# A change to a kernel

A Trainium2 kernel in raw Bass. Each change is traced through the code before it is run; then its result is given, and at the end why.

## The inputs

From the reference program:

~~~python
D_MODEL = 2048
BATCH = 1
SEQ = 256
DEPTH = 1
DEC_BATCH = 8
DEC_SEQ = 4
PAST_LEN = 2048
PAGE_SIZE = 128
MIX_WIDTH = D_MODEL
GLA_WIDTH = MIX_WIDTH // 2
GLA_HEADS = 4
GLA_DV = GLA_WIDTH // GLA_HEADS
GLA_DK = GLA_DV // 2
GLA_GATE_RANK = 16
GLA_TAU = 16.0
GLA_CHUNK = 16
MOBA_WIDTH = MIX_WIDTH - GLA_WIDTH
MOBA_HEADS = 8
MOBA_DH = MOBA_WIDTH // MOBA_HEADS
MOBA_BLOCK = 256
MOBA_TOPK = 3
MOBA_QBLOCK = 16
PEER_HEADS = 8
PEER_NKEYS = 128
PEER_EXPERTS = PEER_NKEYS * PEER_NKEYS
PEER_TOPK = 16
PEER_QDIM = 128
PEER_TOKEN_BLOCK = 128
PLE_DIM = 256
RMS_EPS = 1e-6
IN_WIDTHS = (GLA_HEADS * GLA_DK, GLA_HEADS * GLA_DK, GLA_WIDTH, GLA_WIDTH, GLA_GATE_RANK,
             MOBA_WIDTH, MOBA_WIDTH, MOBA_WIDTH)
IN_TOTAL = sum(IN_WIDTHS)
kernel_name = 'hymba_gla_moba_peer_decode_step'
_drawn_inputs = setup_inputs
def setup_inputs(seed: int = 0) -> dict:
    key = jax.random.key(seed)
    ks = jax.random.split(key, 24)
    n_pages = PAST_LEN // PAGE_SIZE
    n_used = DEC_BATCH * n_pages
    n_phys = n_used + (n_used + 3) // 4
    D = D_MODEL
    gla_k = GLA_HEADS * GLA_DK
    def nrm(k, shape, s=1.0):
        return s * jax.random.normal(k, shape, jnp.float32)
    return {
        'x_prompt': nrm(ks[0], (BATCH, SEQ, D)),
        'x_sample': nrm(ks[1], (DEC_BATCH, DEC_SEQ, D)),
        'cache_k': nrm(ks[2], (DEPTH, n_phys, PAGE_SIZE, MOBA_HEADS, MOBA_DH)),
        'cache_v': nrm(ks[3], (DEPTH, n_phys, PAGE_SIZE, MOBA_HEADS, MOBA_DH)),
        'state_gla': nrm(ks[4], (DEPTH, DEC_BATCH, GLA_HEADS, GLA_DK, GLA_DV)),
        'page_table': jax.random.permutation(ks[5], n_phys)[:n_used].reshape(DEC_BATCH, n_pages).astype(jnp.int32),
        'p_prompt': nrm(ks[6], (DEPTH, BATCH, SEQ, PLE_DIM)),
        'p_sample': nrm(ks[7], (DEPTH, DEC_BATCH, DEC_SEQ, PLE_DIM)),
        'g_mix': 1.0 + nrm(ks[8], (DEPTH, D), 0.1),
        'w_in': nrm(ks[9], (DEPTH, D, IN_TOTAL), D ** -0.5),
        'w_gate_up': nrm(ks[10], (DEPTH, GLA_GATE_RANK, gla_k), GLA_GATE_RANK ** -0.5),
        'b_gate': nrm(ks[11], (DEPTH, gla_k), 0.1),
        'g_gla_out': 1.0 + nrm(ks[12], (DEPTH, GLA_DV), 0.1),
        'w_out': nrm(ks[13], (DEPTH, MIX_WIDTH, D), MIX_WIDTH ** -0.5),
        'g_ffn': 1.0 + nrm(ks[14], (DEPTH, D), 0.1),
        'w_peer_q': nrm(ks[15], (DEPTH, D, PEER_HEADS * PEER_QDIM), D ** -0.5),
        'peer_sub_keys': nrm(ks[16], (DEPTH, PEER_HEADS, 2, PEER_NKEYS, PEER_QDIM // 2), (PEER_QDIM // 2) ** -0.5),
        'peer_u': nrm(ks[17], (DEPTH, PEER_EXPERTS, D), D ** -0.5),
        'peer_v': nrm(ks[18], (DEPTH, PEER_EXPERTS, D), PEER_HEADS ** -0.5),
        'w_ple_gate': nrm(ks[19], (DEPTH, D, D), D ** -0.5),
        'w_ple_proj': nrm(ks[20], (DEPTH, PLE_DIM, D), PLE_DIM ** -0.5),
        'g_final': 1.0 + nrm(ks[21], (D,), 0.1),
    }
def setup_inputs(seed=0):
    import zlib
    import numpy as np
    out = dict(_drawn_inputs(seed))
    spreads = {}
    factors = {}
    for name, (base, spread) in spreads.items():
        noise = np.random.default_rng([zlib.crc32(name.encode()), seed]).standard_normal(out[name].shape)
        drawn = base * np.exp(spread * noise) if base else spread * noise
        out[name] = __import__('jax').numpy.asarray(drawn.astype(out[name].dtype))
    for name, factor in factors.items():
        out[name] = (out[name] * factor).astype(out[name].dtype)
    return out
~~~

## The kernel

This version passes the check below. Parts that the changes do not touch are left out, as marked.

~~~python
from contextlib import ExitStack
import numpy as np
import concourse.bass as bass
from concourse import mybir
F32 = mybir.dt.float32
I32 = mybir.dt.int32
U32 = mybir.dt.uint32
ALU = mybir.AluOpType
ACT = mybir.ActivationFunctionType
AX = mybir.AxisListType
P = 128
D = 2048
KT = D // P
# ... lines 14 to 16 left out
N = T + TS
# ... lines 18 to 20 left out
GH, GDK, GDV = 4, 128, 256
MH, DH = 8, 128
RANK = 16
PH, PK, PKEYS = 8, 16, 128
# ... lines 25 to 31 left out
QG, KG, RG, VG, QM, KM, VM = 0, 4, 8, 16, 24, 32, 40
OT = VG
NIN = 48
NMO = 24
NGL = NIN - NMO
LATE_TILES = 6
NOUT, NPQ, NPLE = 16, 8, 16
SLOTS = 4
WT = KT * P
WS = WT + KT * RANK
# ... lines 42 to 53 left out
class Link:
    def __init__(self, eng, sem):
        self.eng, self.sem, self.n, self.turn, self.per = eng, sem, 0, None, 0
    def count(self):
        return self.n if self.turn is None else self.turn * self.per + self.n
    def __call__(self, ins):
        self.n += 1
        ins.then_inc(self.sem, 1)
        self.eng.wait_ge(self.sem, self.count())
# ... lines 63 to 68 left out
def program(nc, A, O):
    ctx = ExitStack()
    with ctx:
        def sb(name, shape, dt=F32):
            return ctx.enter_context(nc.sbuf_tensor(name, shape, dt))
        def sem(name):
            return ctx.enter_context(nc.semaphore(name))
        xT = sb("xT", [P, KT, N])
        aT = sb("aT", [P, KT, N])
        wring = sb("wring", [P, SLOTS, WS])
        big = sb("big", [P, 28160])
# ... lines 80 to 84 left out
        rstd = sb("rstd", [P, N])
        gmix = sb("gmix", [P, KT])
        gffn = sb("gffn", [P, KT])
# ... lines 88 to 96 left out
        proj = big[:, 0:NIN * N].rearrange("p (j n) -> p j n", n=N)
        vnat = big[:, NIN * N:NIN * N + 3 * D].rearrange("p (t c) -> p t c", c=D)
        kept = ([vnat[:, t, i * 512:(i + 1) * 512] for t in range(3) for i in range(2)] +
                [subk[:, :, :].rearrange("p h k -> p (h k)")[:, i * 512:(i + 1) * 512] for i in range(2)])
        flatx = xT[:, :, :].rearrange("p k n -> p (k n)")
        flata = aT[:, :, :].rearrange("p k n -> p (k n)")
        chunk = [r[:, i * GH * N:(i + 1) * GH * N].rearrange("p (h n) -> p h n", n=N)
                 for r in (flatx, flata) for i in range(4)]
        cumb, dist_e, eq, ek = chunk[0:4]
        late23 = wring[:, 2:SLOTS, :].rearrange("p s w -> p (s w)")
        qs, ks = (late23[:, i * GH * N:(i + 1) * GH * N].rearrange("p (h n) -> p h n", n=N) for i in range(2))
# ... lines 108 to 111 left out
        gsp = st[:, 1024:2048]
# ... lines 113 to 126 left out
        kend = kflat[:, 4096:4096 + 3 * 512].rearrange("p (t c) -> p t c", c=512)
        kendT = kflat[:, 5632:5632 + GH * N].rearrange("p (h n) -> p h n", n=N)
        pprobT = [kflat[:, 6784 + i * 384:7168 + i * 384] for i in range(2)]
        late = flatx[:, GH * N:]
# ... lines 131 to 161 left out
        qpT = big[:, 2 * D:2 * D + PH * N].rearrange("p (h n) -> p h n", n=N)
        wflat = wring[:, :, :].rearrange("p s w -> p (s w)")
# ... lines 164 to 188 left out
        r0 += 32
        posf = big[:, r0:r0 + 32].rearrange("p (s k) -> p s k", k=16)
        r0 += 32
        exf = big[:, r0:r0 + 48].rearrange("p (s k) -> p s k", k=16)
        r0 += 48
# ... lines 194 to 199 stand in the diff
        late0, late1 = (wflat[:, 2 * WS + k * D:2 * WS + (k + 1) * D] for k in range(2))
        pnat = [late0, st[:, 0:D]]
        ynat = [cnat[:, 0, :], late1]
        passing = [late0, st[:, 0:D], late1]
        homes = [passing[p % 3] for p in range(8)] + [uring[(NU - UR + i) % UR] for i in range(UR)] + [cnat[:, 2, :]]
        again = [vring2[(NU - VR + i) % VR] for i in range(VR)]
        assert len(homes) == KT and len(again) == TRANSIENT
        home_of = {j: (again + homes[TRANSIENT:])[p] for p, j in enumerate(GATE_ORDER)}
        emb = big[:, 0:KT * T].rearrange("p (t j n) -> p j t n", t=2, n=P)
        embt = big[:, 0:KT * T].rearrange("p (t c) -> p t c", t=2)
# ... lines 210 to 213 left out
        sqa = rstd[:, 0:T]
# ... lines 215 to 219 left out
        raw = kflat[:, 0:KT * N].rearrange("p (k n) -> p k n", n=N)
        wz = kflat[:, KT * N:KT * N + KT * ZW].rearrange("p (k r) -> p k r", r=ZW)
        zT = st[:, 0:N]
        wgu = st[:, 512:1024]
        ps = ctx.enter_context(nc.psum_tensor("ps", [P, 8, 512], F32))
        epsc = small[:, 20:21]
        def sems(text):
            return [sem(n) for n in text.split()]
        subk_in = sem("subk_in")
        const_in, x_again, late_in, ple_in = sems("const_in x_again late_in ple_in")
        x_in = [sem(f"x_in{q}") for q in range(4)]
        sums_done, attn_in, gproj_free, gbank_free = sems("sums_done attn_in gproj_free gbank_free")
        gproj_in = [sem(f"gproj_in{j}") for j in range(2)]
        snat_out, snat_mm = sems("snat_out snat_mm")
        w_in = [sem(f"w_in{k}") for k in range(SLOTS)]
        w_slots_free = sem("w_slots_free")
        banks_free = sem("banks_free")
        ones_set, eps_set, gmix_in, raw_set = sems("ones_set eps_set gmix_in raw_set")
        squares, sum_sq, roots, normed, y_ready = sems("squares sum_sq roots normed y_ready")
# ... lines 239 to 244 left out
        og_mm, og_out, gs_mm, gs_out = sems("og_mm og_out gs_mm gs_out")
        state_in = [sem(f"state_in{i}") for i in range(2)]
# ... lines 247 to 250 left out
        k_in = [sem(f"k_in{i}") for i in range(4)]
        v_in = [sem(f"v_in{i}") for i in range(3)]
# ... lines 253 to 258 left out
        query_mm, query_out, score_mm, score_out, cn_mm, cn_out = sems("query_mm query_out score_mm score_out cn_mm cn_out")
        u_in = [sem(f"u_in{k}") for k in range(UR)]
        vt_in = [sem(f"vt_in{k}") for k in range(VR)]
        top_done, exp_done, late_idx, u_read, gelu_done, coef_done = sems("top_done exp_done late_idx u_read gelu_done coef_done")
        diag_set, pe_units, yn_out, yt_mm, yt_out = sems("diag_set pe_units yn_out yt_mm yt_out")
        sig_done, gate_done, el_done, sqr_done, ssq_mm, tile_mm = sems("sig_done gate_done el_done sqr_done ssq_mm tile_mm")
        pass_in = [sem(f"pass_in{k}") for k in range(3)]
        wple_in = ([(pass_in[p % 3], 16 * (p // 3 + 1)) for p in range(8)] +
                   [(w_in[k], (NMO + NOUT) // SLOTS * 16 + (64 if k < 2 else 0) + 16) for k in range(SLOTS)] +
                   [(x_in[k], 32) for k in range(4)])
# ... lines 269 to 274 stand in the diff
        block = ctx.enter_context(nc.Block())
        TT = [(0, P), (P, P), (T, TS)]
        NG = NPG // 4
        vbank = (0, 1, 2, 3, 0, 1, 4, 5, 3, 0, 4, 5)
        gbank = [(3, 0)[n % 2] for n in range(NGL - LATE_TILES)] + [2] * LATE_TILES
        place = [n if n < 8 else VG + n - 8 if n < 16 else RG + n - 16 for n in range(NGL)]
        W_OUT, W_PQ = NMO // SLOTS, (NMO + NOUT) // SLOTS
# ... lines 282 to 294 left out
        def _(sp):
            consts = ((ident[:, :], A["ident"]), (masks[:, :, :], A["masks"]),
                      (gffn[:, :], A["g_ffn"]), (gfin[:, :], A["g_fin"]),
# ... lines 298 to 301 left out
            for k in range(SLOTS):
                sp.dma_start(wring[:, k, 0:WT], A["w_in"][k + NIN - NMO, :, :]).then_inc(w_in[k], 16)
            for dst, src in consts:
                sp.dma_start(dst, src).then_inc(const_in, 16)
            def weights(turn, width, src, first):
                for k in range(SLOTS):
                    sp.wait_ge(w_slots_free, (turn + first) * SLOTS + k + 1)
                    sp.dma_start(wring[:, k, 0:width], src[bass.ds(turn * SLOTS + k, 1), :, :]
                                 .rearrange("a p w -> p (a w)")).then_inc(w_in[k], 16)
            def k_pages(group, ring):
                for pg in range(4):
                    page = sp.value_load(pages[0:1, bass.ds(group * 4 + pg, 1)], min_val=0, max_val=n_pages - 1)
                    sp.dma_start(kpage[ring * 4 + pg],
                                 A["kT"][bass.ds(page, 1), :, :].rearrange("a p c -> p (a c)")).then_inc(k_in[ring], 16)
            def v_pages(group):
# ... lines 317 to 322 left out
                for pg in range(4):
                    page = sp.value_load(pages[0:1, group * 4 + pg:group * 4 + pg + 1], min_val=0, max_val=n_pages - 1)
                    sp.dma_start(vpage[(group % 3) * 4 + pg],
                                 A["v"][bass.ds(page, 1), :, :].rearrange("a p c -> p (a c)")).then_inc(v_in[group % 3], 16)
            def gla_weights(n):
# ... lines 328 to 331 left out
                sp.dma_start(wring[:, n % 2, 0:WT], A["w_in"][n, :, :]).then_inc(gproj_in[n % 2], 16)
            def moba_weights(i, k):
                sp.wait_ge(w_slots_free, i * SLOTS + k + 1)
                sp.dma_start(wring[:, k, 0:WT], A["w_in"][bass.ds(i * SLOTS + k + NIN - NMO, 1), :, :]
# ... lines 336 to 375 left out
            for t, (lo, n) in enumerate(TT):
                sp.dma_start(O["v_new"][lo:lo + n, :], vnat[0:n, t, 1024:2048]).then_inc(kv_stored, 16)
            sp.dma_start(O["k_new"], proj[:, KM:KM + MH, :]).then_inc(kv_stored, 16)
# ... lines 379 to 391 left out
            for k in range(SLOTS):
# ... lines 393 to 399 left out
                sp.dma_start(wring[:, k, 0:WT], A["w_out"][k, :, :]).then_inc(w_in[k], 16)
            sp.wait_ge(kv_stored, 16 * 4)
            sp.wait_ge(og_done, 8)
            sp.dma_start(xT[:, :, :], A["xT"]).then_inc(x_again, 16)
            with sp.Fori(1, NOUT // SLOTS) as i:
                weights(i, WT, A["w_out"], W_OUT)
            for h in range(NPQ):
                if h < 2:
                    sp.wait_ge(w_slots_free, NMO + NOUT + h + 1)
                else:
                    sp.wait_ge(query_mm, h - 1)
                sp.dma_start(wring[:, h % 2, 0:WT], A["w_pq"][h, :, :]).then_inc(w_in[h % 2], 16)
                if h == 1:
                    sp.wait_ge(gs_out, 1)
                    sp.dma_start(O["s_prompt"], gsp).then_inc(kv_stored, 16)
# ... lines 415 to 442 left out
        def _(pool):
            pool.memset(ones[:, :], 1.0).then_inc(ones_set, 1)
            def state_load(b, par):
                pool.dma_start(gstate[par], A["s0"][bass.ds(b, 1), :, :].rearrange("a p c -> p (a c)")).then_inc(state_in[par], 16)
            def state_store(b, par):
                pool.wait_ge(state_new, b + 1)
                then_plain(pool)
                pool.dma_start(O["s_new"][bass.ds(b, 1), :, :].rearrange("a p c -> p (a c)"), gstate[par]).then_inc(state_out, 16)
# ... lines 451 to 462 left out
            def gather_u(j):
# ... lines 464 to 470 left out
                pool.indirect_dma_start(uring[j % UR], None, A["u"],
                                        bass.IndirectOffsetOnAxis(ap=eidx[:, j:j + 1], axis=0)).then_inc(u_in[j % UR], 16)
            def gather_v(j):
                before = j - VR
                if before >= 0:
                    pool.wait_ge(pe_units, before + 1)
# ... lines 477 to 482 stand in the diff
                if j == 1:
                    pool.wait_ge(query_mm, NPQ)
                if j == 3:
                    pool.wait_ge(cn_mm, 12)
                gather_u(j + LAG)
# ... lines 488 to 497 left out
        def _(act):
            own = Link(act, act_own)
            for q in range(4):
                act.dma_start(xT[:, 4 * q:4 * q + 4, :], A["xT"][:, 4 * q:4 * q + 4, :]).then_inc(x_in[q], 16)
            def root(n):
                act.wait_ge(sum_sq, n)
                act.activation(rstd[:, :], ps[:, 7, 0:N], ACT.Sqrt, bias=epsc, scale=1.0 / D).then_inc(roots, 1)
            def copy_out(i, first, dst):
                for k in range(SLOTS):
                    act.wait_ge(w_slots_free, (i + first) * SLOTS + k + 1 + SLOTS)
                    act.activation(dst[:, bass.ds(i * SLOTS + k, 1), :].rearrange("p a n -> p (a n)"), ps[:, k, 0:N],
                                   ACT.Copy).then_inc(banks_free, 1)
            def value_out(m):
# ... lines 511 to 513 left out
                act.activation(vnat[0:n, t, (2 * (m < 6) + q) * 512:(2 * (m < 6) + q + 1) * 512], ps[0:n, vbank[m], :], ACT.Copy).then_inc(vt_out, 1)
            act.wait_ge(eps_set, 1)
            act.activation(small[:, 22:23], epsc, ACT.Square)
            for q in range(4):
                act.wait_ge(x_in[q], 16)
                act.activation(sq1[:, 4 * q:4 * q + 4, :], xT[:, 4 * q:4 * q + 4, :], ACT.Square).then_inc(squares, 1)
            root(1)
            act.wait_ge(z_done, 1)
            act.activation(zT, ps[:, 6, 0:N], ACT.Copy).then_inc(z_out, 1)
            act.wait_ge(const_in, 16 * NCONST)
            act.wait_ge(gate_mm, 1)
            for h in range(GH):
                act.activation(eq[:, h, :], ps[:, 4 + h, 0:N],
                               ACT.Identity, bias=bgate[:, h:h + 1]).then_inc(gate_out, 1)
            act.wait_ge(gate_out, GH)
# ... lines 529 to 531 left out
            act.wait_ge(banks_free, 2 * SLOTS)
            with act.Fori(1, NMO // SLOTS) as i:
                copy_out(i, 0, proj[:, NIN - NMO:NIN, :])
            for m in range(6):
                value_out(m)
            def gla_out(n):
                act.wait_ge(gproj_free, n + 1)
                act.activation(proj[:, place[n], :], ps[:, gbank[n], 0:N], ACT.Copy).then_inc(gbank_free, 1)
# ... lines 540 to 543 left out
            def probabilities_out(b):
                act.wait_ge(pT_mm, b + 1)
                act.activation(sprobT, ps[:, 4, :], ACT.Copy).then_inc(pT_out, 1)
                act.activation(sownT, ps[0:TS, 5, 0:TS], ACT.Copy).then_inc(pT_out, 1)
# ... lines 548 to 567 left out
            def prompt_exps(h):
# ... lines 569 to 571 left out
                act.activation(pbias[s], pdist, ACT.Copy, scale=2.0 ** (-8.0 * (h + 1) / MH)).then_inc(pb_done, 1)
# ... lines 573 to 576 left out
            def prompt_copies(h):
                act.wait_ge(pt_mm, h + 1)
                act.activation(pprobT[h % 2], ps[:, 7, 0:384], ACT.Copy).then_inc(pt_out, 1)
                act.wait_ge(po_mm, h + 1)
                act.activation(proj[:, OT + 8 + h, 0:T], ps[:, 7, 0:T], ACT.Copy).then_inc(po_out, 1)
            act.wait_ge(late_in, 32)
            for m in range(len(LEVELS) + 1):
                decays(m)
                if m == 0:
                    for t, (lo, n) in enumerate(TT):
                        act.wait_ge(kend_t, t + 1)
                        act.activation(kend[0:n, t, :], ps[0:n, 4 + t, :], ACT.Copy).then_inc(kend_out, 1)
# ... lines 589 to 595 left out
            act.activation(proj[:, RG:RG + 8, :], proj[:, RG:RG + 8, :], ACT.Silu).then_inc(silu_done, 1)
            for h in range(GH):
                act.wait_ge(og_out, 2 * h + 2)
                act.activation(osq[:, 2 * h:2 * h + 2, :], proj[:, OT + 2 * h:OT + 2 * h + 2, :], ACT.Square).then_inc(og_sq, 1)
            for h in range(GH):
# ... lines 601 to 609 stand in the diff
            def scores_copied(h):
                act.wait_ge(score_mm, h + 1)
                for hf in range(2):
                    act.activation(scores01[:, h, :, hf, :], ps[:, 2 + 2 * (h % 2) + hf, 0:2 * P].rearrange("p (t k) -> p t k", k=P),
                                   ACT.Copy).then_inc(score_out, 1)
            def turned(t):
                for q in range(4):
                    act.wait_ge(cn_mm, 4 * t + q + 1)
                    act.activation(cnat[:, t, q * 512:(q + 1) * 512], ps[:, 4 + q, :], ACT.Copy).then_inc(cn_out, 1)
            def exponentials(head):
                c = slice(head * PK, (head + 1) * PK)
                act.wait_ge(top_done, tops.index(head) + 1)
                act.activation(weight[:, c], topv[:, c], ACT.Exp, bias=negm[:, head:head + 1],
                               accum_out=rsum[:, head:head + 1]).then_inc(exp_done, 1)
            def gelu(turn_):
# ... lines 625 to 632 stand in the diff
                if h >= 2:
                    scores_copied(h - 1)
                if h == 3:
                    exponentials(0)
                if h == 6:
# ... lines 638 to 642 left out
            for q in range(4):
                act.wait_ge(score_mm, PH + q + 1)
                act.activation(scores2[:, q // 2, 4 * (q % 2):4 * (q % 2) + 4].rearrange("p a k -> p (a k)"), ps[:, q, :], ACT.Copy).then_inc(score_out, 1)
            turned(2)
            def embedding_out(m):
                act.wait_ge(emb_mm, m + 1)
                if m < 4:
                    act.activation(cnat[:, 0, m * 512:(m + 1) * 512], ps[:, 1 + m % 3, :], ACT.Copy).then_inc(emb_out, 1)
                elif m == 4:
                    act.activation(embs, ps[:, 1 + m % 3, :], ACT.Copy).then_inc(emb_out, 1)
                else:
                    act.wait_ge(u_read, 2 * P)
                    act.activation(cnat[:, 1, (m - 5) * 512:(m - 4) * 512], ps[:, 1 + m % 3, :], ACT.Copy).then_inc(emb_out, 1)
            def diagonals(a, b):
                for j in range(a, b):
# ... lines 658 to 661 left out
                    act.activation(diag[:, j % 4, 0:n], token[:, :], ACT.Copy, scale=coef[:, j:j + 1]).then_inc(diag_set, 1)
                    if j - 2 in EMB_AT[:-1]:
                        embedding_out(EMB_AT.index(j - 2))
            def natural_out(t):
                act.wait_ge(pe_units, (t + 1) * P)
                for c in range(4):
                    act.activation(ynat[t][:, c * 512:(c + 1) * 512], ps[:, 4 * t + c, :], ACT.Copy).then_inc(yn_out, 1)
# ... lines 669 to 702 left out
            act.activation(rstd[:, 0:T], ps[:, 3, 0:T], ACT.Sqrt, bias=epsc, scale=1.0 / D).then_inc(roots, 1)
# ... lines 704 to 706 left out
            act.activation(hs, ps[:, 0, :], ACT.Copy).then_inc(sample_step, 1)
            act.wait_ge(sample_step, HST_MM)
            act.activation(hsT, ps[:, 1, :], ACT.Copy).then_inc(sample_step, 1)
# ... lines 710 to 716 left out
        def _(pe):
            for s_, n in ((w_slots_free, SLOTS), (banks_free, SLOTS), (kept_in, 2),
                          (gbank_free, 2)):
                pe.sem_inc(s_, n)
            def sum_squares(n):
                pe.wait_ge(sq_added, n)
                pe.matmul(ps[:, 7, 0:N], ones[:, :], rstd[:, :], start=True, stop=True).then_inc(sum_sq, 1)
            def tiles(i, first, rhs, normed_first=None):
                for k in range(SLOTS):
                    pe.wait_ge(w_in[k], (i + first + 1) * 16)
                    pe.wait_ge(banks_free, (i + first) * SLOTS + k + 1)
                    for kt in range(KT):
                        if k == 0 and normed_first is not None:
                            pe.wait_ge(normed, normed_first + kt + 1)
# ... lines 731 to 744 left out
            pe.wait_ge(normed, KT)
# ... lines 746 to 765 left out
            def half_tile(i, k, half):
                if not half:
                    pe.wait_ge(w_in[k], (i + 1) * 16)
                    pe.wait_ge(banks_free, i * SLOTS + k + 1)
# ... lines 770 to 773 left out
            pe.wait_ge(gate_out, GH)
# ... lines 775 to 787 left out
            pe.wait_ge(banks_free, SLOTS + NMO)
# ... lines 789 to 904 left out
            def level(m):
# ... lines 906 to 910 left out
                else:
                    for t in range(2):
                        for h in range(GH):
                            mm = pe.matmul(ps[:, t, h * P:(h + 1) * P], k_[:, h, t * P:(t + 1) * P],
                                           q_[:, h, t * P:(t + 1) * P], start=True, stop=True)
                if m <= 2:
                    for h in range(GH):
                        mm = pe.matmul(ps[0:TS, 2, h * TS:(h + 1) * TS], k_[:, h, T:N], q_[:, h, T:N], start=True, stop=True)
                mm.then_inc(lev_mm, 1)
            def request_state(b):
# ... lines 921 to 924 left out
                for h in range(GH):
                    pe.matmul(ps[h * TS:(h + 1) * TS, 3, 0:GDV], qeb[b % 2][:, h * TS:(h + 1) * TS], gstate[b % 2][:, h * GDV:(h + 1) * GDV],
                              start=(b == 0), stop=(b == DB - 1), tile_position=(0, h * TS), skip_group_check=True)
                for h in range(GH):
                    mm = pe.matmul(ps[:, 4 + h // 2, (h % 2) * GDV:(h % 2 + 1) * GDV], kend[0:TS, 2, h * P:(h + 1) * P],
                                   vb[b % 2][:, h * GDV:(h + 1) * GDV], start=True, stop=True)
                mm.then_inc(state_mm, 1)
            def prompt_scores(h):
                if h:
                    pe.wait_ge(pq_s, h)
                pe.matmul(ps[:, 6, 0:P], proj[:, QM + h, 0:P], proj[:, KM + h, 0:P], start=True, stop=True)
                pe.matmul(ps[:, 6, P:3 * P], proj[:, QM + h, P:T], proj[:, KM + h, 0:T], start=True, stop=True).then_inc(pq_mm, 1)
            def prompt_values(h):
# ... lines 938 to 945 left out
                v0, v1 = (vnat[:, t, 1024 + h * DH:1024 + (h + 1) * DH] for t in range(2))
# ... lines 947 to 952 left out
            for t, (lo, n) in enumerate(TT):
                for h in range(GH):
# ... lines 955 to 975 left out
            for j in range(8):
# ... lines 977 to 980 left out
                v0, v1, v2 = (vnat[0:n, t, h * GDV + c * P:h * GDV + (c + 1) * P] for t, (_, n) in enumerate(TT))
# ... lines 982 to 986 left out
            for h in range(GH):
# ... lines 988 to 993 left out
            def out_half(k, half):
                for kt in range(8 * half, 8 * half + 8):
                    if not half:
                        pe.wait_ge(og_done, kt + 1)
                    mm = pe.matmul(ps[:, k, 0:N], wring[:, k, kt * P:(kt + 1) * P], proj[:, OT + kt, :], start=(kt == 8), stop=(kt == 7))
                if not half:
                    mm.then_inc(w_slots_free, 1)
            for k in range(SLOTS):
                pe.wait_ge(w_in[k], (W_OUT + 1) * 16)
                pe.wait_ge(banks_free, W_OUT * SLOTS + k + 1)
                out_half(k, 1)
            for k in range(SLOTS):
# ... lines 1006 to 1025 stand in the diff
                if h == 1:
                    pe.wait_ge(cn_out, 4)
                if h >= 2:
                    pe.wait_ge(score_out, 2 * h - 2)
                for t in range(2):
                    for hf in range(2):
                        rows = slice(64 * hf, 64 * hf + 64)
                        mm = pe.matmul(ps[:, 2 + 2 * (h % 2) + hf, t * P:(t + 1) * P], qpT[rows, h, t * P:(t + 1) * P],
                                       subk[rows, h, :], start=True, stop=True)
                mm.then_inc(score_mm, 1)
            def sample_scores():
                pe.wait_ge(score_out, 2 * PH)
                for q in range(4):
                    for f in range(4):
                        h, hf = 4 * (q % 2) + f, q // 2
                        rows = slice(64 * hf, 64 * hf + 64)
                        for c in range(4):
                            mm = pe.matmul(ps[c * TS:(c + 1) * TS, q, f * P:(f + 1) * P], qpT[rows, h, T:N], subk[rows, h, :],
                                           start=True, stop=True, tile_position=(64 * hf, c * TS), skip_group_check=True)
                    mm.then_inc(score_mm, 1)
            def turn_normed(t):
                lo, n = TT[t]
                for q in range(4):
# ... lines 1049 to 1052 left out
                    for f in range(4):
                        kt = 4 * q + f
                        if t < 2:
                            mm = pe.transpose(ps[:, 4 + q, f * P:(f + 1) * P], aT[:, kt, lo:lo + n], ident[:, :])
                        else:
                            for c in range(4):
                                mm = pe.matmul(ps[c * TS:(c + 1) * TS, 4 + q, f * P:(f + 1) * P], aT[:, kt, T:N], ident[:, :],
                                               start=True, stop=True, tile_position=(0, c * TS), skip_group_check=True)
                    mm.then_inc(cn_mm, 1)
# ... lines 1062 to 1067 stand in the diff
                if h >= 2:
                    head_scores(h - 1)
            head_scores(NPQ - 1)
            turn_normed(1)
            sample_scores()
# ... lines 1073 to 1094 left out
            def back(t):
                pe.wait_ge(yn_out, 4 * t + 4)
                for kt in range(KT):
# ... lines 1098 to 1108 left out
            def sample_residual():
                pe.wait_ge(yt_out, 1)
                for f in range(4):
                    for c in range(4):
                        pe.matmul(ps[c * TS:(c + 1) * TS, 0, f * P:(f + 1) * P], xT[:, 4 * c + f, T:N], ident[:, :],
# ... lines 1114 to 1122 left out
            def gate_tile(j):
# ... lines 1124 to 1126 left out
                for kt in range(KT):
                    mm = pe.matmul(ps[:, 4 + j % 4, 0:T], homes[j][:, kt * P:(kt + 1) * P], xT[:, kt, 0:T], start=(kt == 0), stop=(kt == KT - 1))
# ... lines 1129 to 1153 left out
            for f in range(4):
# ... lines 1155 to 1157 left out
                for kt in range(KT):
# ... lines 1159 to 1166 left out
        def _(dve):
            own = Link(dve, dve_own)
            dve.memset(epsc, EPS).then_inc(eps_set, 1)
            def normalise(n, src, dst, gain, then):
                dve.wait_ge(roots, n)
                own(dve.reciprocal(rstd[:, :], rstd[:, :]))
                for kt in range(KT):
                    dve.scalar_tensor_tensor(out=dst[:, kt, :], in0=src[:, kt, :], scalar=gain[:, kt:kt + 1],
                                             in1=rstd[:, :], op0=ALU.mult, op1=ALU.mult).then_inc(then, 1)
# ... lines 1176 to 1179 left out
            for kt in range(KT):
                if kt % 4 == 0:
                    dve.wait_ge(x_in[kt // 4], 16)
                dve.tensor_scalar(raw[:, kt, :], xT[:, kt, :], gmix[:, kt:kt + 1], None, ALU.mult).then_inc(raw_set, 1)
# ... lines 1184 to 1190 left out
            for k in range(SLOTS):
                dve.wait_ge(w_slots_free, SLOTS + k + 1)
                dve.tensor_tensor(proj[:, NIN - NMO + k, :], ps[:, k, 0:N], rstd[:, :], ALU.mult).then_inc(banks_free, 1)
            dve.wait_ge(gate_out, GH)
# ... lines 1195 to 1212 left out
            def queries(b):
                dve.tensor_copy(qpad.rearrange("p (h x) -> p h x", x=TS + TQ)[:, :, 0:TQ],
                                proj[:, QM:QM + MH, bass.ds(T + b * TQ, TQ)]).then_inc(qp_done, 1)
            def keep_scores(b):
# ... lines 1217 to 1219 left out
                dve.scalar_tensor_tensor(out=kept[b], in0=bank, scalar=SCALE, in1=sbias, op0=ALU.mult, op1=ALU.add).then_inc(kept_in, 1)
            def attended(b):
# ... lines 1222 to 1225 left out
                for c in range(2):
                    dve.scalar_tensor_tensor(out=so[:, c * 512:(c + 1) * 512].rearrange("p (h k) -> p h k", k=DH),
                                             in0=ps[:, 6 + c, :].rearrange("p (h k) -> p h k", k=DH), scalar=small[:, 18:19],
                                             in1=ofhead[:, 4 * c:4 * c + 4].rearrange("p (h o) -> p h o", o=1).broadcast_to([P, 4, DH]),
                                             op0=ALU.mult, op1=ALU.mult).then_inc(so_out, 1)
            def softmax(b):
# ... lines 1232 to 1248 left out
                dve.tensor_scalar(sel, sel, -1.0, -NEG, ALU.add, ALU.mult).then_inc(sel_in, 1)
# ... lines 1250 to 1255 left out
                dve.tensor_scalar(negmax, negmax, ownmax, -1.0, ALU.max, ALU.mult).then_inc(top_in, 1)
# ... lines 1257 to 1262 left out
                dve.reciprocal(small[:, 18:19], ps[:, 2, 0:1]).then_inc(rden_done, 1)
            dve.wait_ge(banks_free, 3 * SLOTS)
# ... lines 1265 to 1275 left out
            dve.tensor_copy(proj[:, OT + 8:OT + 16, T:N], ps[:, 2, 0:MH * TS].rearrange("p (h t) -> p h t", t=TS)).then_inc(sot_out, 1)
# ... lines 1277 to 1282 left out
            dve.tensor_scalar(proj[:, QG:QG + 4, :], proj[:, QG:QG + 4, :], float(GDK) ** -0.5, None, ALU.mult).then_inc(lev_in, 1)
# ... lines 1284 to 1292 left out
            def decayed(m):
# ... lines 1294 to 1296 left out
                dve.tensor_tensor(ks[:, :, 0:n], proj[:, KG:KG + 4, 0:n], ek[:, :, 0:n], ALU.mult).then_inc(lev_in, 1)
                dve.wait_ge(lev_in, m + 2)
            def add_level(m):
# ... lines 1300 to 1308 left out
                for c, n, w, to, tmp in parts:
                    mk = mask[0:n, 0:w].rearrange("p (o t) -> p o t", o=1).broadcast_to([n, GH, w])
                    ins = dve.tensor_tensor(v(tmp if m else to, w), v(ps[0:n, c, 0:GH * w], w), mk, ALU.mult)
# ... lines 1312 to 1317 left out
            def own_values(b):
                dve.tensor_scalar(vb[b % 2], vnat[0:TS, 2, 0:1024], tokb[:, b:b + 1], None, ALU.mult)
                dve.tensor_tensor(qeb[b % 2].rearrange("p (h t) -> p h t", t=TS), qe[:, :, :],
                                  ofrequest[:, b * TS:(b + 1) * TS].rearrange("p (o t) -> p o t", o=1).broadcast_to([P, GH, TS]),
                                  ALU.mult).then_inc(vb_done, 1)
            def request_state(b):
                dve.wait_ge(state_mm, b + 1)
                for h in range(GH):
                    s_ = gstate[b % 2][:, h * GDV:(h + 1) * GDV]
                    ins = dve.scalar_tensor_tensor(out=s_, in0=s_, scalar=ebend[:, h, b:b + 1],
                                                   in1=ps[:, 4 + h // 2, (h % 2) * GDV:(h % 2 + 1) * GDV], op0=ALU.mult, op1=ALU.add)
                ins.then_inc(state_new, 1)
            def prompt_scores(h):
# ... lines 1331 to 1335 left out
                own(dve.scalar_tensor_tensor(out=pprob[s], in0=ps[:, 6, 0:384], scalar=SCALE, in1=pbias[s], op0=ALU.mult, op1=ALU.add))
                dve.tensor_reduce(small[:, 4 * s:4 * s + 1], pprob[s][:, 0:P], AX.X, ALU.max, negate=True)
                dve.tensor_reduce(small[:, 4 * s + 1:4 * s + 2], pprob[s][:, P:3 * P], AX.X, ALU.max, negate=True).then_inc(pq_s, 1)
            def prompt_probabilities(h):
                s = h % 2
                dve.wait_ge(pe_done, 2 * h + 2)
                own(dve.reciprocal(small[:, 8 + 4 * s:10 + 4 * s], small[:, 8 + 4 * s:10 + 4 * s]))
                dve.tensor_scalar(pprob[s][:, 0:P], pprob[s][:, 0:P], small[:, 8 + 4 * s:9 + 4 * s], None, ALU.mult)
                dve.tensor_scalar(pprob[s][:, P:3 * P], pprob[s][:, P:3 * P], small[:, 9 + 4 * s:10 + 4 * s], None, ALU.mult).then_inc(pp_done, 1)
# ... lines 1345 to 1347 left out
            own(dve.tensor_tensor(qe[:, :, :], qe[:, :, :], proj[:, QG:QG + 4, T:N], ALU.mult))
            dve.tensor_tensor(kendT, kendT, proj[:, KG:KG + 4, :], ALU.mult).then_inc(kend_in, 1)
# ... lines 1350 to 1362 left out
            dve.tensor_copy(snat, ps[:, 3, 0:GDV]).then_inc(snat_out, 1)
# ... lines 1364 to 1366 left out
            for c in range(2):
                ins = dve.tensor_copy(proj[:, OT + c:OT + 8:2, T:N], ps[:, 3, 256 + c * P:256 + (c + 1) * P].rearrange("p (h t) -> p h t", t=TS))
            own(ins)
            for j in range(8):
                o_, b_ = proj[:, OT + j, :], ps[:, 4 + j % 2, 0:N]
# ... lines 1372 to 1377 left out
            for h in range(GH):
                dve.wait_ge(og_rt, h + 1)
                own(dve.reciprocal(ek[:, h, :], ek[:, h, :]))
                for j in (2 * h, 2 * h + 1):
                    ins = dve.scalar_tensor_tensor(out=proj[:, OT + j, :], in0=proj[:, OT + j, :], scalar=ggla[:, j % 2:j % 2 + 1],
                                                   in1=ek[:, h, :], op0=ALU.mult, op1=ALU.mult)
                own(ins)
                for j in (2 * h, 2 * h + 1):
                    dve.tensor_tensor(proj[:, OT + j, :], proj[:, OT + j, :], proj[:, RG + j, :], ALU.mult).then_inc(og_done, 1)
# ... lines 1387 to 1390 left out
            own(dve.memset(rstd[:, :], 0.0))
            with dve.Fori(0, NOUT // SLOTS) as i:
                own.enter(i, 2 * SLOTS)
                for k in range(SLOTS):
                    dve.wait_ge(w_slots_free, (i + W_OUT) * SLOTS + k + 1 + SLOTS)
# ... lines 1396 to 1405 stand in the diff
                    for l, x in enumerate(lists):
                        ins = dve.max(values[l][:, at], x)
                    own(ins)
                    then_plain(dve)
                    for l, x in enumerate(lists):
# ... lines 1411 to 1424 left out
            def top_pairs(head):
# ... lines 1426 to 1433 left out
                dve.tensor_scalar(negm[:, head:head + 1], top1[:, 0:1], -1.0, None, ALU.mult)
# ... lines 1435 to 1440 left out
                for s in range(2):
                    ins = dve.tensor_tensor(onehot[:, s], onehot[:, s], halff[:, s].rearrange("p (o i) -> p o i", o=1).broadcast_to([P, 16, 16]), ALU.mult)
                own(ins)
                own(dve.tensor_reduce(exf[:, 0:2], onehot, AX.X, ALU.add))
                own(dve.scalar_tensor_tensor(out=exf[:, 2], in0=exf[:, 0], scalar=float(PKEYS), in1=exf[:, 1], op0=ALU.mult, op1=ALU.add))
                dve.tensor_copy(eidx[:, column:column + PK], exf[:, 2]).then_inc(top_done, 1)
            def weights_of(head):
                c = slice(head * PK, (head + 1) * PK)
                dve.wait_ge(exp_done, exps.index(head) + 1)
                own(dve.reciprocal(rsum[:, head:head + 1], rsum[:, head:head + 1]))
                own(dve.tensor_scalar(weight[:, c], weight[:, c], rsum[:, head:head + 1], None, ALU.mult))
            def coefficients(turn_):
                c = slice(turn_ * UNITS, (turn_ + 1) * UNITS)
                dve.wait_ge(gelu_done, turn_ + 1)
                dve.tensor_tensor(coef[:, c], weight[:, c], ghid[:, c], ALU.mult).then_inc(coef_done, 1)
            def dots(a, b):
                for j in range(a, b):
# ... lines 1458 to 1460 left out
                    dve.tensor_tensor_reduce(prod, uring[j % UR], cnat[:, tile_of(j), :], 1.0, 0.0, ALU.mult, ALU.add,
# ... lines 1462 to 1467 left out
            def add_back(t):
                lo, n = TT[t]
                dve.wait_ge(yt_mm, t + 1)
                for q in range(4):
                    x_ = xT[:, 4 * q:4 * q + 4, lo:lo + n]
                    ins = dve.tensor_tensor(x_, x_, ps[:, 4 * (t % 2) + q, :].rearrange("p (k n) -> p k n", n=P)[:, :, 0:n], ALU.add)
                ins.then_inc(yt_out, 1)
# ... lines 1475 to 1480 stand in the diff
                more, rest = i + 1 < heads, 1 <= i <= PH
                if i + 1 < PH:
                    dve.wait_ge(score_out, 2 * i + 4)
                dots(j0, j0 + 2)
                if more:
# ... lines 1486 to 1508 left out
            def gated(j):
# ... lines 1510 to 1513 left out
                dve.tensor_tensor(e_, e_, pairs(gate[j % 2]), ALU.mult).then_inc(gate_done, 1)
                dve.wait_ge(gate_done, j + 1)
                dve.tensor_tensor(e_, e_, pairs(xT[:, GATE_ORDER[j], 0:T]), ALU.add).then_inc(el_done, 1)
# ... lines 1517 to 1550 left out
            dve.wait_ge(roots, 3)
            own(dve.reciprocal(rstd[:, 0:T], rstd[:, 0:T]))
            for j in range(NPLE):
                dve.scalar_tensor_tensor(out=emb[:, j, :, :], in0=emb[:, j, :, :], scalar=gfin[:, j:j + 1], in1=pairs(rstd[:, 0:T]),
                                         op0=ALU.mult, op1=ALU.mult).then_inc(y_ready, 1)
            dve.wait_ge(sample_step, HST_MM)
            dve.wait_ge(sample_step, GATES_OUT)
            own(dve.tensor_tensor(gates, gates, embs, ALU.mult))
            dve.tensor_tensor(hs, hs, gates, ALU.add).then_inc(sample_step, 1)
            dve.wait_ge(sample_step, SS_OUT)
            own(dve.reciprocal(ssum, ssum))
            dve.scalar_tensor_tensor(out=hs, in0=hs, scalar=ssum, in1=gfins, op0=ALU.mult, op1=ALU.mult).then_inc(sample_step, 1)
# ... lines 1563 to 1580 left out
    own = [np.where((tok // TQ == b) & (tok % TQ <= row_q), row_slope * (tok % TQ - row_q), NEG) for b in range(DB)]
# ... lines 1582 to 1647 left out
~~~

## The check

Each version is built for the chip and then run in the instruction-level simulator with its race detector on. The run must end, and the outputs must be finite and agree with the reference within bounds. A version can fail by a data race, a semaphore race, a deadlock, NaN or inf, wrong values, a read of memory that it has not written, or a refusal by the build. The simulator fills memory that was never written with NaN and refuses most reads of bytes that still belong to an earlier tile. The race detector takes semaphore waits and drains, with what follows from them, as order. Queue order serves between TensorE's matmuls and transposes, except in the row-tile case below; on another engine it does not order a compute instruction's write after an earlier compute instruction's read, whatever the distance. It also counts as data races, when nothing orders them, two engines on one PSUM bank and 32-partition quadrant, reads included; two matmuls from different row tiles of one tiling mode into one bank and quadrant; and two Pool instructions in which different Q7 cores both read or both write the same 16 partitions, the cores being counted from each operand's start partition. A wait on an engine's compute instruction covers its earlier compute instructions. Most reads of SBUF or PSUM bytes last written under another tensor's name are refused, padding included.

## Change 1, to the kernel above

~~~diff
--- before.py
+++ after.py
@@ -194,6 +194,7 @@
         iota16 = big[:, r0:r0 + 16]
         assert r0 + 16 <= 28160
         sq1 = proj[:, 0:KT, :]
+        rawh = proj[:, KM:KM + KT, :]
         sqt = st[:, 0:N]
         assert 2 * D + 512 <= 2 * WS
         pleT = masks[:, :, :].rearrange("p m t -> p (m t)")[:, 0:PLE // P * N].rearrange("p (k n) -> p k n", n=N)
@@ -269,6 +270,7 @@
         again_in = [sem(f"again_in{k}") for k in range(3)] + gproj_in
         again_at = [16] * 3 + [NGL // 2 * 16 + 16] * 2
         sq_summed = sem("sq_summed")
+        rawh_set = sem("rawh_set")
         sample_step = sem("sample_step")
         dve_own, act_own, stored, kv_stored, waits_over = sems("dve_own act_own stored kv_stored waits_over")
         HS_OUT, HST_MM, HST_OUT, GATES_MM, GATES_OUT, HS_NEW, HS_SQ, SS_MM, SS_OUT, YS_READY = range(1, 11)
@@ -477,6 +479,7 @@
                 then_plain(pool)
                 pool.indirect_dma_start(vring2[j % VR], None, A["vt"],
                                         bass.IndirectOffsetOnAxis(ap=eidx[:, j:j + 1], axis=0)).then_inc(vt_in[j % VR], 16)
+            pool.wait_ge(gs_mm, 1)
             for j in range(LAG):
                 gather_u(j)
             for j in range(EVEN):
@@ -601,9 +604,6 @@
                 act.wait_ge(og_ssum, h + 1)
                 act.activation(ek[:, h, :], ps[:, 6 + h % 2, 0:N], ACT.Sqrt, bias=epsc, scale=1.0 / GDV).then_inc(og_rt, 1)
             root(2)
-            act.wait_ge(gs_mm, 1)
-            own(act.activation(gsp[:, 0:512], ps[:, 4, :], ACT.Copy))
-            act.activation(gsp[:, 512:1024], ps[:, 5, :], ACT.Copy).then_inc(gs_out, 1)
             def query_copied(h):
                 act.wait_ge(query_mm, h + 1)
                 act.activation(qpT[:, h, :], ps[:, h % 2, 0:N], ACT.Copy).then_inc(query_out, 1)
@@ -625,8 +625,10 @@
                 c = slice(turn_ * UNITS, (turn_ + 1) * UNITS)
                 act.wait_ge(u_read, (turn_ + 1) * UNITS)
                 act.activation(ghid[:, c], hid[:, c], ACT.Gelu).then_inc(gelu_done, 1)
-            query_copied(0)
             scores_copied(0)
+            act.wait_ge(gs_mm, 1)
+            own(act.activation(gsp[:, 0:512], ps[:, 4, :], ACT.Copy))
+            act.activation(gsp[:, 512:1024], ps[:, 5, :], ACT.Copy).then_inc(gs_out, 1)
             turned(0)
             for h in range(1, NPQ):
                 query_copied(h)
@@ -1006,20 +1008,25 @@
                 out_half(k, 0)
             with pe.Fori(1, NOUT // SLOTS) as i:
                 tiles(i, W_OUT, proj[:, OT:OT + KT, :])
-            sum_squares(2)
-            for h in range(GH):
-                for t in range(2):
-                    mm = pe.matmul(ps[:, 4 + h // 2, (h % 2) * GDV:(h % 2 + 1) * GDV], kend[:, t, h * P:(h + 1) * P],
-                                   vnat[:, t, h * GDV:(h + 1) * GDV], start=(t == 0), stop=(t == 1))
-            mm.then_inc(gs_mm, 1)
+            def prompt_state():
+                for h in range(GH):
+                    for t in range(2):
+                        mm = pe.matmul(ps[:, 4 + h // 2, (h % 2) * GDV:(h % 2 + 1) * GDV], kend[:, t, h * P:(h + 1) * P],
+                                       vnat[:, t, h * GDV:(h + 1) * GDV], start=(t == 0), stop=(t == 1))
+                mm.then_inc(gs_mm, 1)
             def query_tile(h):
                 pe.wait_ge(w_in[h % 2], (NMO + NOUT) // SLOTS * 16 + (h // 2 + 1) * 16)
                 if h >= 2:
                     pe.wait_ge(query_out, h - 1)
+                if h == 0:
+                    pe.wait_ge(banks_free, (W_OUT + NOUT // SLOTS) * SLOTS + 1)
                 for kt in range(KT):
                     if h == 0:
-                        pe.wait_ge(normed, KT + kt + 1)
-                    mm = pe.matmul(ps[:, h % 2, 0:N], wring[:, h % 2, kt * P:(kt + 1) * P], aT[:, kt, :], start=(kt == 0), stop=(kt == KT - 1))
+                        pe.wait_ge(rawh_set, kt + 1)
+                    mm = pe.matmul(ps[:, h % 2, 0:N], wring[:, h % 2, kt * P:(kt + 1) * P], (aT if h else rawh)[:, kt, :],
+                                   start=(kt == 0), stop=(kt == KT - 1))
+                    if h == 0 and kt == KT - 3:
+                        sum_squares(2)
                 mm.then_inc(query_mm, 1)
             def head_scores(h):
                 pe.wait_ge(query_out, h + 1)
@@ -1062,6 +1069,9 @@
             pe.wait_ge(subk_in, 16)
             query_tile(0)
             head_scores(0)
+            prompt_state()
+            pe.wait_ge(normed, 2 * KT)
+            pe.wait_ge(gs_out, 1)
             turn_normed(0)
             for h in range(1, NPQ):
                 query_tile(h)
@@ -1396,10 +1406,21 @@
                     x_ = xT[:, bass.ds(i * SLOTS + k, 1), :].rearrange("p a n -> p (a n)")
                     dve.tensor_tensor(x_, x_, ps[:, k, 0:N], ALU.add).then_inc(banks_free, 1)
                     dve.wait_ge(banks_free, (i + W_OUT) * SLOTS + k + 1 + SLOTS)
+                    dve.tensor_scalar(rawh[:, bass.ds(i * SLOTS + k, 1), :].rearrange("p a n -> p (a n)"), x_,
+                                      gffn[:, bass.ds(i * SLOTS + k, 1)], None, ALU.mult).then_inc(rawh_set, 1)
                     add_square(x_)
                 own.leave(NOUT // SLOTS)
             dve.sem_inc(sq_added, 1)
-            normalise(2, xT, aT, gffn, normed)
+            dve.wait_ge(roots, 2)
+            own(dve.reciprocal(rstd[:, :], rstd[:, :]))
+            def normed_by(a, b):
+                for kt in range(a, b):
+                    dve.scalar_tensor_tensor(out=aT[:, kt, :], in0=xT[:, kt, :], scalar=gffn[:, kt:kt + 1],
+                                             in1=rstd[:, :], op0=ALU.mult, op1=ALU.mult).then_inc(normed, 1)
+            normed_by(0, 5)
+            dve.wait_ge(query_mm, 1)
+            dve.tensor_tensor(qpT[:, 0, :], ps[:, 0, 0:N], rstd[:, :], ALU.mult).then_inc(query_out, 1)
+            normed_by(5, 9)
             def top16(lists, values, index):
                 for r in range(2):
                     at = slice(8 * r, 8 * r + 8)
@@ -1475,6 +1496,8 @@
             dve.wait_ge(score_out, 2)
             top_lists(0)
             top_pairs(0)
+            normed_by(9, KT)
+            dve.wait_ge(gs_mm, 1)
             dve.wait_ge(cn_out, 4)
             for i in range(heads):
                 j0 = i * PK
~~~

### Trace

1. The hunks in order.
 - `rawh`: view of `big`, `proj` tiles KM=32 to 47.
 - `rawh_set`: one new semaphore.
 - Pool: `wait_ge(gs_mm, 1)` before the first gathers.
 - ACT: the two `gsp` copies (banks 4, 5) move from after `root(2)` to after `scores_copied(0)`; `query_copied(0)` goes.
 - PE: the state matmuls become `prompt_state()`, called later. `sum_squares(2)` moves inside `query_tile(0)`, which now reads `rawh` and waits on `banks_free` and `rawh_set`.
 - PE call site: `prompt_state()`, then waits on `normed` and `gs_out` before `turn_normed(0)`.
 - DVE loop: `rawh` write through `gffn`.
 - DVE after it: `normalise(2)` split 0–5, 5–9, 9–16, with head 0's query scaled from bank 0 and `query_out` raised.
 - DVE: wait on `gs_mm` before `cn_out`.

2. Bounds of `rawh`. N = 256+32 = 288. Tiles 32 to 47 are `big` columns 9216 to 13823; `vnat` starts at 48*288 = 13824. The output projection reads OT=16 to 31, columns 4608 to 9215. There is no overlap with either.

3. Do old readers of tiles 32–47 still run when `rawh` is written? The k_new store reads KM tiles. SP waits `kv_stored` 64 (three v_new plus one k_new) before loading xT again under `x_again`. The DVE adds into that xT; its wait on the reload is in the left-out lines 1387–1390, but the passing add already needs it. PE reads of `proj[:, KM+h]` come before the output matmuls, whose `w_slots_free` the DVE waits on, and a wait on an engine's compute instruction covers its earlier compute instructions. Those readers are finished.

4. Loop trips. For i=0, k=0 the DVE adds, waits `banks_free` (0+6)*4+0+1+4 = 29, then writes tile 0 and raises `rawh_set` to 1. For i=2, k=1, tile 9 gives 10. For i=3, k=3, tile 15 gives 16. PE waits kt+1, so each tile is written before its read, and the x_ read follows its own completion wait. `gffn` is ordered by ACT's `const_in` wait and then `gate_out`, on which the DVE waits. It is a [P, 1] fp32 scalar with one SBUF tensor input, legal for VectorE. Its offset depends on the loop register; the Trainium skill does not say how a builder treats that, so no refusal is inferred. The added instruction raises no `dve_own`, so `own.enter(i, 2 * SLOTS)` keeps its count.

5. Bank 0 reuse. Is the last output tile in bank 0 evacuated before `query_tile(0)`? That is tile 24+12 = 36, numbered from zero; it brings `banks_free` to 4+37 = 41. The new wait is (6+4)*4+1 = 41. Equal. Banks 2 and 3, written by `head_scores(0)`, were last tiles 38 and 39; PE has by then seen `rawh_set` 16, issued after both adds completed. Bank 1 for head 1 is also covered.

6. `sum_squares(2)` sits at kt == 13 inside the bank 0 accumulation. It writes bank 7. The Trainium skill's PSUM page limits a first matmul's clearing of written bits to its own bank and quadrants, so bank 0's partial sum survives; kt 14 and 15 go on adding. Its wait, `sq_added` 2, is met by the DVE's increment after the loop, which needs nothing from the query tile.

7. Arithmetic of head 0. `rawh` is x times gain; the matmul sums over features, and rstd depends only on the token column. Multiplying bank 0 by `rstd` [P, N], equal on all partitions through the ones matmul, gives the same query. The reciprocal goes through `own`, so the later read is not stale. The operands are one PSUM and one SBUF input with fp32 out, legal. The target is columns 4096 to 4383, under tile 16 at 4608; it touches RG tiles 14 and 15, whose last shown reads raised `og_done`, which PE waited on before matmuls the DVE later waited for.

8. Can `query_out` be met by different increments? Value 1 comes from the DVE. ACT's first increment is for head 1, after `query_mm` 2, and PE issues that tile only after `head_scores(0)` waited on value 1. The increments are chained. `query_tile(2)` waits `query_out` 1, so its bank 0 write follows the DVE read.

9. Deadlock trace.
 - DVE waits `roots` 2; ACT waits `sum_sq` 2; PE reaches it with `rawh_set` 14, already raised.
 - DVE does five normed tiles and waits `query_mm` 1; PE finishes tile 0. DVE raises `query_out`; PE runs `head_scores(0)` then `prompt_state()`, raising `gs_mm`, then waits `normed` 32.
 - ACT copies scores at `score_mm` 1, then waits `gs_mm`, copies the state and raises `gs_out`.
 - DVE has normed 9, waits `score_out` 2, runs the first lists and pairs, then norms 7 more: 16+5+4+7 = 32. Its `gs_mm` wait is already satisfiable.
 - PE goes on, ACT turns, `cn_out` reaches 4. No cycle is printed.

10. SP waits `gs_out` at h == 1, before weights h=2. Does PE need anything after that wait before `gs_mm`? It needs `w_in` 0, loaded at h=0, and `subk_in`. The subk load is left out. The passing code needed it before `query_tile(0)`, while SP at h=2 waits `query_mm` 1, so an SP load must precede h=2. A place directly behind the store would stall, but no printed line puts it there.

11. Banks 4, 5 and 7. `prompt_state` writes 4 and 5 after their `og` users; ACT copies them, and `turn_normed(0)` waits `gs_out`. Bank 7 is read by root(2), which the `roots` and `normed` waits put before the new transposes. No two engines meet there.

12. Longer life of `kend` and `vnat`. PE now reads them after `head_scores(0)`. Writers that could come earlier include Pool gathers, held by `gs_mm`; `cnat`, behind `cn_mm`; `prod` in dots, behind the new DVE wait; and `scores01` plus the first top lists, which may run beside `prompt_state`. The offsets of the last two are in the left-out lines 164 to 188. The aT tiles were already normalised beside these matmuls in the passing version, whose DVE had only `roots` to wait for, and ACT's reordered copies touch only `gsp`. Nothing printed shows an overlap, though this stays the open place.

13. Remaining reads: `aT` for heads 1 and up and for `turn_normed` follow `normed` 32. xT is not altered until `add_back`. Gathers that may overwrite `rawh` follow `gs_mm`, which follows its last PE read.

14. Weighing: every printed wait has a source and every count agrees. The riskiest new access is the late `kend`/`vnat` read, closed for gathers by `pool.wait_ge(gs_mm, 1)` and for later DVE work by `dve.wait_ge(gs_mm, 1)`. A race between it and hidden scratch placement is the main remaining doubt. The forecast is a pass.

Verdict before the run: it passes the check (chance of passing: 75 in 100).

### Result

The version passed the check. It also gave the right result on a Trainium2 chip.

## Why change 1 passed

A near version failed with a data race:

~~~text
RaceCondition: Single-core race (core 0)
WRITE(big) without proper synchronization with prior op READ(big) which is PE instruction #2889, but this WRITE is only synchronized with PE instructions through #2888. The current op is SDMA packets on SWDGE queue 0 (qPoolDynamic) engines 0,1,2,3,4,5,6,7,8,9,10,11,12,13,14,15 (#19 on engine 0).
Prior Instruction I-10057 :  PE Matmult out=[dt.float32@ps_set+2048:[[4096, 128], [1, 256]]] in=[dt.float32@big_set+13824:[[28160, 128], [1, 256]], dt.float32@big_set+24064:[[28160, 128], [1, 128]]] start_tensor_calc=True stop_tensor_calc=False tile_size=(128, 128) tile_position=(0, 0) 
[cut]
~~~

From that version to this one:

~~~diff
--- before.py
+++ after.py
@@ -480,4 +480,5 @@
                 pool.indirect_dma_start(vring2[j % VR], None, A["vt"],
                                         bass.IndirectOffsetOnAxis(ap=eidx[:, j:j + 1], axis=0)).then_inc(vt_in[j % VR], 16)
+            pool.wait_ge(gs_mm, 1)
             for j in range(LAG):
                 gather_u(j)
@@ -1497,4 +1498,5 @@
             top_pairs(0)
             normed_by(9, KT)
+            dve.wait_ge(gs_mm, 1)
             dve.wait_ge(cn_out, 4)
             for i in range(heads):
~~~

The change moves the state matmuls into `prompt_state()`, behind `head_scores(0)`, so `kend` and `vnat` in `big` are read much later. The easiest break is a gather landing on them. `pool.wait_ge(gs_mm, 1)` stands before the first `gather_u(j)`. `mm.then_inc(gs_mm, 1)` sits on the last state matmul, and that wait covers the earlier ones too.

The near version lacks the line. Its message names a write of `big` by SWDGE queue 0, the queue of the Pool gathers, against PE #2889. That matmul writes `ps` from element 2048, which is bank 4. It reads `big` from 13824, which is `vnat` (48*288), and from 24064, which is `kend` (19968+4096). It starts a group without ending it, so it is h=0, t=0 of `prompt_state()`. The write was ordered only through #2888, likely the last matmul of `head_scores(0)`, reached through `score_mm`, `score_out` and the index work of `top_pairs(0)`. The gather's own index wait is not printed.

The added DVE wait comes after `top_pairs(0)`, so it could not hold back the first gathers. What it prevents by itself is not run. In the version before the change the state matmuls came before `query_tile(0)` and the head scores, so the index chain already followed them.

The rule is the check's: a gather's write over bytes that an earlier matmul reads needs semaphore waits or drains, with what follows from them, to order it after that read.

The trace in hindsight. The forecast was right. Step 12 decided it: it asked which writers could meet the later `kend` and `vnat` reads and named the Pool gathers "held by gs_mm". Step 14 tied that to the right line, and the message confirms the hazard. Recounted: 9216 to 13823, `banks_free` 29 and 41, `normed` 16+5+4+7 = 32, `kv_stored` 64, kt 13. 

Steps 3, 10 and 12 rested partly on left-out lines: the DVE's wait on the reload, the place of the subk load, and the offsets of `scores01` and the scratch. The simulator's pass settles the subk deadlock doubt and finds no race in the hidden placements; the chip run gave the right result.

To carry over. When matmuls are moved later past the work that produces gather indices, check that each gather over the bytes they read follows a wait that covers those matmuls, such as one on their own semaphore or on a later matmul's. The index chain no longer orders the gathers after them.
